# A change to a kernel

A Trainium2 kernel in raw Bass. Each change is traced through the code before it is run; then its result is given, and at the end why.

## The inputs

From the reference program:

~~~python
D_MODEL = 1024
BATCH = 1
SEQ = 128
DEPTH = 2
DEC_BATCH = 1
DEC_SEQ = 512
PAST_LEN = 128
GRID_W = 64
D_MIX = D_MODEL
D_ATTN = D_MIX // 2
D_CONV = D_MIX - D_ATTN
N_HEADS = 4
HEAD_DIM = D_ATTN // (2 * N_HEADS)
V_DIM = 2 * HEAD_DIM
CONV_W = 3
D_FF = 2816
ROPE_BASE = 10000.0
EPS = 1e-6
Q_BLOCK = 128
N_MOD = 6
D_IN = 3 * D_ATTN + 3 * D_CONV
SPLITS = (D_ATTN, 2 * D_ATTN, 3 * D_ATTN, 3 * D_ATTN + D_CONV, 3 * D_ATTN + 2 * D_CONV)
kernel_name = 'hybrid_diffattn_shortconv_dit_step'
_drawn_inputs = setup_inputs
def setup_inputs(seed: int = 0) -> dict:
    key = jax.random.key(seed)
    ks = jax.random.split(key, 24)
    f32 = jnp.float32
    nrm = lambda k, shape, s: jax.random.normal(k, shape, f32) * s
    return {
        'x_prompt': nrm(ks[0], (BATCH, SEQ, D_MODEL), 1.0),
        'x_sample': nrm(ks[1], (DEC_BATCH, DEC_SEQ, D_MODEL), 1.0),
        'cache_k': nrm(ks[2], (DEC_BATCH, DEPTH, PAST_LEN, N_HEADS, 2, HEAD_DIM), 1.0),
        'cache_v': nrm(ks[3], (DEC_BATCH, DEPTH, PAST_LEN, N_HEADS, V_DIM), 1.0),
        'c': nrm(ks[4], (DEC_BATCH, D_MODEL), 1.0),
        'c_ctx': nrm(ks[5], (D_MODEL,), 1.0),
        'w_mod': nrm(ks[6], (DEPTH, D_MODEL, N_MOD * D_MODEL), D_MODEL ** -0.5),
        'b_mod': nrm(ks[7], (DEPTH, N_MOD * D_MODEL), 0.02),
        'norm1_g': 1.0 + nrm(ks[8], (DEPTH, D_MODEL), 0.02),
        'w_in': nrm(ks[9], (DEPTH, D_MODEL, D_IN), D_MODEL ** -0.5),
        'q_norm_g': 1.0 + nrm(ks[10], (DEPTH, HEAD_DIM), 0.02),
        'k_norm_g': 1.0 + nrm(ks[11], (DEPTH, HEAD_DIM), 0.02),
        'lambda_q1': nrm(ks[12], (DEPTH, HEAD_DIM), 0.1),
        'lambda_k1': nrm(ks[13], (DEPTH, HEAD_DIM), 0.1),
        'lambda_q2': nrm(ks[14], (DEPTH, HEAD_DIM), 0.1),
        'lambda_k2': nrm(ks[15], (DEPTH, HEAD_DIM), 0.1),
        'subln_g': 1.0 + nrm(ks[16], (DEPTH, V_DIM), 0.02),
        'conv_w': nrm(ks[17], (DEPTH, CONV_W, D_CONV), CONV_W ** -0.5),
        'conv_norm_g': 1.0 + nrm(ks[18], (DEPTH, D_CONV), 0.02),
        'w_out': nrm(ks[19], (DEPTH, D_MIX, D_MODEL), D_MIX ** -0.5),
        'norm2_g': 1.0 + nrm(ks[20], (DEPTH, D_MODEL), 0.02),
        'w_up': nrm(ks[21], (DEPTH, D_MODEL, 2 * D_FF), D_MODEL ** -0.5),
        'ffn_conv_w': nrm(ks[22], (DEPTH, CONV_W, 2 * D_FF), CONV_W ** -0.5),
        'w_down': nrm(ks[23], (DEPTH, D_FF, D_MODEL), D_FF ** -0.5),
    }
def setup_inputs(seed=0):
    import zlib
    import numpy as np
    out = dict(_drawn_inputs(seed))
    spreads = {}
    factors = {'norm1_g': 2.932,
     'q_norm_g': 8.0,
     'lambda_q1': 3.171,
     'lambda_q2': 4.166,
     'lambda_k2': 5.615,
     'subln_g': 6.35,
     'conv_norm_g': 5.401,
     'norm2_g': 3.163}
    for name, (base, spread) in spreads.items():
        noise = np.random.default_rng([zlib.crc32(name.encode()), seed]).standard_normal(out[name].shape)
        drawn = base * np.exp(spread * noise) if base else spread * noise
        out[name] = __import__('jax').numpy.asarray(drawn.astype(out[name].dtype))
    for name, factor in factors.items():
        out[name] = (out[name] * factor).astype(out[name].dtype)
    return out
~~~

## The kernel

This version passes the check below. Parts that the changes do not touch are left out, as marked.

~~~python
import math
from contextlib import ExitStack
import concourse.bass as bass
import numpy as np
from concourse import mybir
F32 = mybir.dt.float32
F32R = mybir.dt.float32r
ALU = mybir.AluOpType
ACT = mybir.ActivationFunctionType
AX = mybir.AxisListType
ds = bass.ds
P = 128
# ... lines 13 to 15 left out
SEQ, DEC, PAST = 128, 512, 128
NH, HD, VD = 4, 64, 128
D_ATTN = D_CONV = 512
FF = 2816
# ... lines 20 to 22 left out
SCALE = HD ** -0.5
# ... lines 24 to 26 left out
TOK_TILES = [C_PROMPT] + [C_SAMPLE + P * i for i in range(DEC // P)]
NT = len(TOK_TILES)
PIECES = [(C_PROMPT, SEQ, 0, C_PROMPT, 0), (C_SAMPLE, HALF - C_SAMPLE, 0, C_SAMPLE, 1),
          (HALF, C_SAMPLE + DEC - HALF, 1, 0, 1)]
TILE_CUTS = [(t, max(c0, h * HALF) - c0, min(c0 + P, (h + 1) * HALF) - max(c0, h * HALF), h, max(c0 - h * HALF, 0))
             for t, c0 in enumerate(TOK_TILES) for h in range(2) if max(c0, h * HALF) < min(c0 + P, (h + 1) * HALF)]
B_RMS = [(5, 6), (5, 6), (3, 4)]
B_SUM, C_SUM = 6, 400
N_KEY = PAST + DEC
TILE_SEQ = [0] + [1] * (DEC // P)
K_PROMPT, K_PAST, K_SAMPLE = 0, SEQ, SEQ + PAST
# ... lines 38 to 122 left out
ROUNDS = NH * NT
# ... lines 124 to 137 left out
def hybrid_step(nc, x_prompt, x_sample, cache_k, cache_v, c_sample, c_ctx, w_mod, b_mod, norm1_g, w_in, q_norm_g,
# ... lines 139 to 141 left out
    with ctx:
        def sb(name, shape, dt=F32, scope=None):
            return (scope or ctx).enter_context(nc.sbuf_tensor(name, shape, dt))
        def sem(name):
            return ctx.enter_context(nc.semaphore(name))
# ... lines 147 to 162 left out
        rope = sb("rope", [P, 2, 4, HD])
# ... lines 164 to 168 left out
        qkg = sb("qkg", [P, 2, DEPTH, HD])
        neglam = sb("neglam", [P, DEPTH])
        lam_s = sb("lam_s", [P, 4])
        eps = sb("eps", [P, 1])
        st8 = sb("st8", [P, 2, 8])
        mx = sb("mx", [P, 2, 2])
        nbias = sb("nbias", [P, 2, 2])
        sums = sb("sums", [P, 2, 2])
        rec = sb("rec", [P, 2, 2])
        ssq_o = sb("ssq_o", [P, ROUNDS])
        vrow = sb("vrow", [P, DEPTH, 3, P], scope=early)
        crow = sb("crow", [P, P], scope=early)
        brow = sb("brow", [1, 768], scope=early)
        lamb = sb("lamb", [P, 4, DEPTH, HD], scope=early)
        lamp = sb("lamp", [P, 2, DEPTH, HD], scope=early)
        xsq = sb("xsq", [P, NT, D], scope=early)
        early.close()
        mix = ExitStack()
        h_hi = sb("h_hi", [P, KT, T], F32R, scope=mix)
        h_lo = sb("h_lo", [P, KT, T], F32R, scope=mix)
        first = ExitStack()
# ... lines 190 to 195 stand in the diff
        v = sb("v", [P, 6, D_ATTN], scope=mix)
        pair = ExitStack()
        mod_p = sb("mod_p", [P, 2, SLOT], scope=pair)
        pair.close()
        cgb = sb("cgb", [P, 2, T], scope=mix)
        tap = tmp
        y = sb("y", [P, 4, T], scope=mix)
        sb("pair_rest", [P, 2 * SLOT - 6 * T], scope=mix)
        norm = ExitStack()
        hn = sb("hn", [P, 4, T], scope=norm)
        norm.close()
        prep = ExitStack()
        qraw = sb("qraw", [P, 2, D_ATTN], scope=prep)
        qn = sb("qn", [P, NT, D_ATTN], scope=prep)
        rt = sb("rt", [P, 2, D_ATTN], scope=prep)
        kc = sb("kc", [P, D_ATTN], scope=prep)
        prep.close()
        stage = ExitStack()
        xin = sb("xin", [P, NT, D], scope=stage)
        stage.close()
        att = ExitStack()
        probs = sb("probs", [P, 2, 2, N_KEY], scope=att)
        o = sb("o", [P, ROUNDS, VD], scope=att)
        att.close()
        mix.close()
        last_out = ExitStack()
        yo = sb("yo", [P, NT, D], scope=last_out)
        last_out.close()
        mlp = ExitStack()
        hc_hi = sb("hc_hi", [P, KH, 4, HALF], F32R, scope=mlp)
# ... lines 226 to 248 left out
        scores = ps[:, 2:5, :].rearrange("p b n -> p (b n)")
        probsT = ps[:, 5:7, :].rearrange("p b n -> p (b n)")
        tmp_h = tmp[:, :, :].rearrange("p a (b n) -> p (a b) n", n=HALF)
        xf = x[:, :, :].rearrange("p t n -> p (t n)")
        raw = raw_all[:, 0:2 * SLOT].rearrange("p (b n) -> p b n", b=2)
        raw_f = raw_all[:, :]
        raw_b = raw_all[:, :].rearrange("p (b n) -> p b n", n=BLK)
        whi_f, wlo_f = (t[:, :, :].rearrange("p b n -> p (b n)") for t in (w_hi, w_lo))
        whi_b, wlo_b = (t.rearrange("p (b n) -> p b n", n=BLK) for t in (whi_f, wlo_f))
        hb_hi, hb_lo = (t[:, :, :, :].rearrange("p k s n -> p k (s n)") for t in (hc_hi, hc_lo))
        hfv = hfull[:, :, :].rearrange("p k (h n) -> p k h n", h=2)
        mf = modv[:, :, :, :].rearrange("p v t s -> p (v t s)")
        raw_full = [sem("raw_full0"), sem("raw_full1")]
        pre_full = [sem("pre_full%d" % u) for u in range(MOD_PRE)]
        hi_done = [sem("hi_done0"), sem("hi_done1")]
        split_full = [sem("split_full0"), sem("split_full1")]
        unit_done = [sem("unit_done0"), sem("unit_done1")]
        mod_used = sem("mod_used")
        row_read, modT_full, mod_ready = sem("row_read"), sem("modT_full"), sem("mod_ready")
        c_in, small_in, rows_in, rope_full, xp_in, kv_in, out_done = (
            sem(s) for s in ("c_in", "small_in", "rows_in", "rope_full", "xp_in", "kv_in", "out_done"))
        part_in = [sem("part_in0"), sem("part_in1")]
# ... lines 271 to 277 stand in the diff
        lam_ready, lam_exp, cT_ready = sem("lam_ready"), sem("lam_exp"), sem("cT_ready")
        xT_full, xT_read = sem("xT_full"), sem("xT_read")
        x_ready, sq_ready, ssq_ready = sem("x_ready"), sem("sq_ready"), sem("ssq_ready")
        stat_full, rms_ready = sem("stat_full"), sem("rms_ready")
        sum_ready = sem("sum_ready")
        diag_ready, rb_full = sem("diag_ready"), sem("rb_full")
        tmp_ready, hh_ready, h_ready = sem("tmp_ready"), sem("hh_ready"), sem("h_ready")
        qkv_full, qkv_read, qsq_ready, qsum_ready, qrms_ready, qk_ready, qkT_full, qkT_read, v_ready = (
            sem(s) for s in ("qkv_full", "qkv_read", "qsq_ready", "qsum_ready", "qrms_ready", "qk_ready",
                             "qkT_full", "qkT_read", "v_ready"))
        nk_out = sem("nk_out")
        conv_full, cg_read, xb_read = sem("conv_full"), sem("cg_read"), sem("xb_read")
        qk_full, max_ready, exp_done, a_ready, aT_full, aT_ready, pv_full, o_read = (
            sem(s) for s in ("qk_full", "max_ready", "exp_done", "a_ready", "aT_full", "aT_ready", "pv_full",
                             "o_read"))
        orms_ready, on_ready, oT_full, oT_hi, oT_read, mix_ready = (
            sem(s) for s in ("orms_ready", "on_ready", "oT_full", "oT_hi", "oT_read", "mix_ready"))
        out_full = sem("out_full")
        xr_ready, hh2_ready, h2_ready, tsum_ready, thi_ready, t_ready = (
            sem(s) for s in ("xr_ready", "hh2_ready", "h2_ready", "tsum_ready", "thi_ready", "t_ready"))
# ... lines 298 to 330 left out
        def _(sp):
# ... lines 332 to 367 left out
            for l in range(DEPTH):
# ... lines 369 to 389 left out
                def mod_pair(h):
                    if h == 6:
                        sp.wait_ge(o_read, ROUNDS * (l + 1))
# ... lines 393 to 402 left out
                def gap_first():
                    sp.wait_ge(o_read, ROUNDS * (l + 1))
# ... lines 405 to 485 left out
                def down_block(c, q):
# ... lines 487 to 496 left out
                    k0 = l * (FF // P) + CH0[c]
                    sp.dma_start(raw[:, q % 2, 0:CHUNKS[c] * DW].rearrange("p (t n) -> p t n", n=DW),
                                 w_down_v[:, k0:k0 + CHUNKS[c], q * DW:(q + 1) * DW]).then_inc(dn_full[q % 2], 16)
# ... lines 500 to 517 left out
        def _(pool):
# ... lines 519 to 527 left out
            for i, src in enumerate((lambda_q1, lambda_k1, lambda_q2, lambda_k2, q_norm_g, k_norm_g)):
# ... lines 529 to 532 left out
            for l in range(DEPTH):
# ... lines 534 to 555 left out
                nc.gpsimd.tensor_tensor(w_lo[:, 1, :], raw[:, 1, :], w_hi[:, 1, :].bitcast(F32), ALU.subtract
                                        ).then_inc(split_full[1], 1)
                for k in range(POOL_FULL, KT):
                    pool.wait_ge(xr_ready, KT * l + k + 1)
                    part = hfull[:, k, C_PROMPT:C_PROMPT + SEQ]
# ... lines 561 to 587 left out
        def _(pe):
            mm = nc.tensor.matmul
            homes = {"p": (mod_p, modp_full), "t": (mod_t, modt_full), "x": (mod_x, modx_full)}
            def gemm(out, b, kt, width, col, mov_hi, mov_lo):
                wh = w_hi[:, b, 0:kt * width].rearrange("p (t n) -> p t n", n=width)
                wl = w_lo[:, b, 0:kt * width].rearrange("p (t n) -> p t n", n=width)
                for k in range(kt):
                    mm(out, wh[:, k, col:col + P], mov_hi(k), start=k == 0, stop=False)
                    mm(out, wh[:, k, col:col + P], mov_lo(k), start=False, stop=False)
                    ins = mm(out, wl[:, k, col:col + P], mov_hi(k), start=False, stop=k == kt - 1)
                return ins
            def mod_sum(l, h, u, b):
# ... lines 600 to 615 left out
                for part in range(2):
                    for q in range(4):
                        k = 4 * part + q
                        ins = mm(ps[QUAD * q:QUAD * (q + 1), sum_bank(l, h), u * UC:(u + 1) * UC], cT[:, k, :],
# ... lines 620 to 632 left out
            def stat(l, which, between=None):
                pe.wait_ge(ssq_ready, 3 * l + (1 + which))
                for last, part in enumerate((ssq, sq)):
# ... lines 636 to 639 left out
                    for t in range(NT):
                        c0 = C_SUM + NT * last + t
                        ins = mm(ps[:, B_SUM, c0:c0 + 1], part[:, TOK_TILES[t]:TOK_TILES[t] + P], ones[:, 0:1],
                                 start=True, stop=True)
                ins.then_inc(stat_full, 1)
            def spread(l, which, t0=0, t1=NT):
                for t, off, n, h, p0 in TILE_CUTS:
# ... lines 647 to 650 left out
                    ins = mm(ps[:, B_RMS[which][h], p0:p0 + n], ones[:, :], diag[:, t * P + off:t * P + off + n],
# ... lines 652 to 670 left out
            def x_sample(ks):
                for k in ks:
# ... lines 673 to 679 left out
            def idle_products(n):
                for _ in range(n):
                    mm(ps[:, 6, 0:P], ones[:, :], ones[:, :], start=True, stop=True)
# ... lines 683 to 707 left out
            mm(ps[:, 1, 0:256], ones[0:1, :], brow[0:1, 512:768], start=True, stop=True)
            mm(ps[:, 0, :], ones[0:1, :], brow[0:1, 0:512], start=True, stop=True).then_inc(setup_full, 1)
# ... lines 710 to 716 left out
            for l in range(DEPTH):
# ... lines 718 to 724 left out
                def qkv_step(b, t, i):
# ... lines 726 to 728 left out
                    mm(ps[:, t, :], h_hi[:, k, col:col + P], wh[:, i, :], start=k == 0, stop=False)
                    mm(ps[:, t, :], h_hi[:, k, col:col + P], wl[:, i, :], start=False, stop=False)
                    return mm(ps[:, t, :], h_lo[:, k, col:col + P], wh[:, i, :], start=False, stop=k == KT - 1)
# ... lines 732 to 804 left out
                for p in range(1, 3):
                    pe.wait_ge(split_full[0], l * SPLIT_SLOT + 2 + p)
                    for t in range(NT):
# ... lines 808 to 811 left out
                        if t:
                            pe.wait_ge(qkT_read, 11 * l + NT * (p - 1) + t)
                        elif p > 1:
                            pe.wait_ge(qkT_read, 11 * l + NT * (p - 1) + 1)
# ... lines 816 to 821 left out
                        qkv_unit(1, t)
                        pair_steps(2 * p + 1, 1, t)
                def conv_half(i):
                    n = C_U + i // 4
                    b, tile, h = n % 2, (i % 4) // 2, i % 2
                    if i % 4 == 0:
                        pe.wait_ge(split_full[b], usable(l, n))
                    if i >= 2:
                        j = i - 2
                        if (j // 4) % 3 == 0:
                            pe.wait_ge(cg_read, 8 * l + (4 * (j // 12) + j % 4 + 1))
                        else:
                            pe.wait_ge(xb_read, 16 * l + (8 * (j // 12) + (j % 12) - 4 + 1))
                    ins = gemm(ps[:, h, 0:HALF], b, KT, UC, tile * P,
                               lambda k: h_hi[:, k, h * HALF:(h + 1) * HALF],
                               lambda k: h_lo[:, k, h * HALF:(h + 1) * HALF])
                    ins.then_inc(unit_done[b] if i % 4 == 3 else conv_full, 1)
                def qk_scores(i):
                    hd, t = divmod(i, NT)
                    if i:
# ... lines 842 to 860 stand in the diff
                def transposes(i):
                    pe.wait_ge(a_ready, ROUNDS * l + (i + 1))
                    if i:
                        pe.wait_ge(aT_ready, ROUNDS * l + i)
                    for j in range(len(key_tiles(i))):
                        ins = nc.tensor.transpose(probsT[:, j * P:(j + 1) * P], probs[:, i % 2, 0, j * P:(j + 1) * P],
                                                  ident[:, :])
                    ins.then_inc(aT_full, 1)
                def pv(i):
                    pe.wait_ge(aT_ready, ROUNDS * l + (i + 1))
                    if i:
                        pe.wait_ge(o_read, ROUNDS * l + i)
                    else:
                        pe.wait_ge(mod_ready, MOD_LAYER_G * l + (MOD_PRE_G + 6))
                    tiles, hd = key_tiles(i), i // NT
                    for j, kt in enumerate(tiles):
                        ins = mm(ps[:, 7, 0:VD], aT[:, j * P:(j + 1) * P], v[:, kt, hd * VD:(hd + 1) * VD],
                                 start=j == 0, stop=j == len(tiles) - 1)
                    ins.then_inc(pv_full, 1)
                pe.wait_ge(v_ready, NT * l + 2)
                pe.wait_ge(v_in, 16 * l + 16)
                for i in range(HALVES):
# ... lines 883 to 886 left out
                    if i < ROUNDS:
                        qk_scores(i)
                    if 2 <= i < ROUNDS + 2:
                        pv(i - 2)
                    if 1 <= i < ROUNDS + 1:
                        transposes(i - 1)
                pe.wait_ge(on_ready, l + 1)
                for t in range(NT):
                    if t == 3:
                        stat(l, 1)
                    for hd in range(NH):
                        ins = nc.tensor.transpose(ps[:, OT_BANKS[t], hd * P:(hd + 1) * P], o[:, hd * NT + t, :],
                                                  ident[:, :])
                    ins.then_inc(oT_full, 1)
                def out_unit(n, b):
                    def chain(j, h, k0=0, k1=KT):
# ... lines 903 to 905 left out
                        for k in range(k0, k1):
# ... lines 907 to 909 left out
                            mm(out, wh[:, k, :], hh, start=k == 0, stop=False)
                            mm(out, wh[:, k, :], hl, start=False, stop=False)
                            ins = mm(out, wl[:, k, :], hh, start=False, stop=k == KT - 1)
# ... lines 913 to 943 left out
                pe.wait_ge(o_read, ROUNDS * l + ROUNDS)
# ... lines 945 to 955 left out
                def gate_tile(g, k):
                    wh, wl = (half[:, g, :].rearrange("p (s t n) -> p s t n", s=2, n=P) for half in (w_hi, w_lo))
                    for s in range(2):
                        for h in range(2):
                            out = ps[:, B_GATE[g][s][h], 0:HALF]
                            hh, hl = (half[:, k % KH, (B21 if k >= KH else B11) + h, :] for half in (hc_hi, hc_lo))
                            mm(out, wh[:, s, k, :], hh, start=k == 0, stop=False)
                            mm(out, wh[:, s, k, :], hl, start=False, stop=False)
                            ins = mm(out, wl[:, s, k, :], hh, start=False, stop=k == KT - 1)
# ... lines 965 to 979 left out
                def product(b, part, bank, first):
                    out = ps[:, bank, 0:HALF]
                    hh, hl, slot = (hc_hi, hc_lo, part) if part < T1 else (ht_hi, ht_lo, part - T1)
                    for k in range(KH):
                        c0 = BLK * b + P * k
                        mm(out, whi_f[:, c0:c0 + P], hh[:, k, slot, :], start=first and k == 0, stop=False,
                           skip_group_check=not first)
                        mm(out, whi_f[:, c0:c0 + P], hl[:, k, slot, :], start=False, stop=False,
                           skip_group_check=not first)
                        ins = mm(out, wlo_f[:, c0:c0 + P], hh[:, k, slot, :], start=False, stop=k == KH - 1,
# ... lines 990 to 1029 left out
                def down(c, m, k0, k1):
# ... lines 1031 to 1033 left out
                    for h in range(2):
                        out = ps[:, down_banks(c, m)[h], 0:HALF]
                        for k in range(k0, k1):
                            gh, gl = (gg[:, k, i, h * HALF:(h + 1) * HALF] for i in range(2))
                            mm(out, wh[:, k, :], gh, start=k == 0, stop=False)
                            mm(out, wh[:, k, :], gl, start=False, stop=False)
                            ins = mm(out, wl[:, k, :], gh, start=False, stop=k == kf - 1)
# ... lines 1041 to 1075 left out
        def _(act):
            A = nc.scalar.activation
            def rows(l, h):
# ... lines 1079 to 1086 left out
                A(mod_row[:, :], ps[:, sum_bank(l, h), :], ACT.Copy).then_inc(row_read, 1)
# ... lines 1088 to 1119 left out
            def split_hi_of(l, n, i=None, size=SLOT):
# ... lines 1121 to 1125 left out
                A(w_hi[:, b, 0:size], raw[:, b, 0:size], ACT.Copy).then_inc(hi_done[b], 1)
            def second_part_hi():
                act.wait_ge(part_in[1], 16)
                A(w_hi[:, 0, 2 * QC:4 * QC], raw[:, 0, 2 * QC:4 * QC], ACT.Copy).then_inc(hi_done[0], 1)
            act.wait_ge(setup_full, 3)
            A(vecs[:, 1, :], ps[:, 6, 0:V_N], ACT.Copy)
            act.wait_ge(setup_full, 4)
            A(qkg[:, :, :, :].rearrange("p a l n -> p (a l n)"), ps[:, 1, 0:256], ACT.Copy)
            A(lamb[:, :, :, :].rearrange("p a l n -> p (a l n)"), ps[:, 0, :], ACT.Copy).then_inc(rows_copied, 1)
            rows(None, 0)
            for j in range(2):
                act.wait_ge(part_in[0], 16)
                A(w_hi[:, 0, j * QC:(j + 1) * QC], raw[:, 0, j * QC:(j + 1) * QC], ACT.Copy).then_inc(part_hi, 1)
            for l in range(DEPTH):
# ... lines 1140 to 1143 left out
                def norm_hi(k):
                    for s, (c0, n) in enumerate(((C_PROMPT, SEQ), (C_SAMPLE, DEC))):
# ... lines 1146 to 1171 left out
                def qk_copy(n):
                    bank = 5 if n == 0 else 6 - (n - 1) % NT % 2
                    if n == 0:
                        dst = kT[:, :, K_PAST:K_PAST + P]
                    elif n <= NT:
                        dst = qT[:, :, (n - 1) * P:n * P]
                    else:
                        t = n - 1 - NT
                        c0 = K_PROMPT if t == 0 else K_SAMPLE + (t - 1) * P
                        dst = kT[:, :, c0:c0 + P]
                    act.wait_ge(qkT_full, 11 * l + (n + 1))
                    A(dst, ps[:, bank, :].rearrange("p (s n) -> p s n", n=P), ACT.Copy).then_inc(qkT_read, 1)
                def item(p, t):
# ... lines 1185 to 1192 left out
                    A(qraw[:, n % 2, :], ps[:, t, :], ACT.Copy).then_inc(qkv_read, 1)
# ... lines 1194 to 1197 left out
                    A(st8[:, n % 2, :], st8[:, n % 2, :], ACT.Sqrt, bias=eps[:, :], scale=1.0 / HD
# ... lines 1199 to 1201 left out
                for p in range(3):
                    for t in range(NT):
                        if t == NT - 1 and p:
                            rows(l, 2 * p)
                        if p > 1 or p == 1 and (l or t > 1):
                            qk_copy(1 + (p - 1) * NT + t)
                    if p:
                        split_hi(2 * p + 2)
                    for t in range(2 if p == 0 else 0, NT):
                        if t == NT - 1 and p:
                            rows(l, 2 * p + 1)
                        if t == 2 and p == 0 and l == 0:
                            rows(l, 1)
                        if t == NT - 1 and p == 0:
                            qk_copy(0)
                        if t == NT - 1:
                            split_hi(2 * p + 3)
                        if p < 2:
                            item(p, t)
                            continue
                        if t < NT - 1:
                            act.wait_ge(qkv_full, 12 * l + (4 * p + t + 1))
# ... lines 1224 to 1231 stand in the diff
                        if i % 4 == 3:
                            act.wait_ge(unit_done[unit % 2], done(l, C_U + unit))
                        else:
                            act.wait_ge(conv_full, 18 * l + (3 * unit + i % 4 + 1))
                        A(cgb[:, tile, h * HALF:(h + 1) * HALF], ps[:, h, 0:HALF], ACT.Copy).then_inc(cg_read, 1)
                    if 1 <= i < ROUNDS + 1:
                        w = P if (i - 1) % NT == 0 else N_KEY
                        act.wait_ge(aT_full, ROUNDS * l + i)
                        A(aT[:, 0:w], probsT[:, 0:w], ACT.Copy).then_inc(aT_ready, 1)
                    if i < ROUNDS:
                        w = P if i % NT == 0 else N_KEY
                        if i == 0:
                            act.wait_ge(nk_out, 16 * l + 16)
                            act.wait_ge(out_done, 16 * l + 16)
                        act.wait_ge(max_ready, ROUNDS * l + (i + 1))
                        for s in range(2):
                            ins = A(probs[:, i % 2, s, 0:w], scores[:, s * N_KEY:s * N_KEY + w], ACT.Exp,
                                    bias=nbias[:, i % 2, s:s + 1], scale=SCALE,
                                    accum_out=sums[:, i % 2, s:s + 1])
                        ins.then_inc(exp_done, 1)
                    if 2 <= i < ROUNDS + 2:
                        r = i - 2
                        act.wait_ge(pv_full, ROUNDS * l + (r + 1))
                        A(o[:, r, :], ps[:, 7, 0:VD], ACT.Copy)
# ... lines 1256 to 1259 left out
                    if 2 <= i < ROUNDS + 2:
                        if r == ROUNDS - 1:
# ... lines 1262 to 1264 left out
                for t in range(NT):
                    c0 = TOK_TILES[t]
                    act.wait_ge(oT_full, NT * l + (t + 1))
                    A(h_hi[:, 0:4, c0:c0 + P], ps[:, OT_BANKS[t], :].rearrange("p (s n) -> p s n", n=P), ACT.Copy,
# ... lines 1269 to 1272 left out
                for h in range(2):
                    for k in range(4):
                        act.wait_ge(tmp_ready, NORMED * l + (NORM1 + 4 * h + k + 1))
                        for c0, n, hf, p0, s in PIECES:
                            if hf == h:
                                ins = A(h_hi[:, 4 + k, c0:c0 + n], tmp_h[:, k, p0:p0 + n], ACT.Copy)
# ... lines 1279 to 1294 left out
                def h_full(k):
                    act.wait_ge(xr_ready, KT * l + k + 1)
                    for c0, n, s in ((C_PROMPT, SEQ, 0), (C_SAMPLE, DEC, 1))[0 if k < POOL_FULL else 1:]:
# ... lines 1298 to 1300 left out
                def h_high(k):
# ... lines 1302 to 1305 left out
                    A(hb_hi[:, k % KH, base:base + T], hfull[:, k, :], ACT.Copy).then_inc(hh2_ready, 1)
# ... lines 1307 to 1312 left out
                def combo_hi(part, kh, h, order):
                    act.wait_ge(tsum_ready, 4 * l + order)
                    A(t_part(part, 0), hfv[:, KH * kh:KH * (kh + 1), h, :], ACT.Copy).then_inc(thi_ready, 1)
                def gate_copy(j):
                    act.wait_ge(unit_done[j], done(l, G_U + j))
                    u = (ub, ub_held)[j]
                    for s in range(2):
                        b0, b1 = B_GATE[j][s]
                        if b1 == b0 + 1:
                            ins = A(u[:, s, :].rearrange("p (h n) -> p h n", h=2), ps[:, b0:b1 + 1, 0:HALF],
                                    ACT.Copy)
                        else:
                            A(u[:, s, 0:HALF], ps[:, b0, 0:HALF], ACT.Copy)
                            ins = A(u[:, s, HALF:T], ps[:, b1, 0:HALF], ACT.Copy)
                    ins.then_inc(gate_read, 1)
                def c21(g):
# ... lines 1329 to 1331 left out
                    A(ub[:, 1, 0:HALF], ps[:, BANKS[bank_set(g)][0], 0:HALF], ACT.Copy, scale=-1.0
                      ).then_inc(c21_ready, 1)
                def centre(g, s):
# ... lines 1335 to 1343 left out
                    A(cen[:, s, :], u[:, s, :], ACT.Copy, scale=vecs[:, l, w:w + 1]).then_inc(cen_ready, 1)
# ... lines 1345 to 1347 left out
                def gate_hi(g):
# ... lines 1349 to 1354 left out
                    A(gg[:, g - CH0[c], 0, :], gt[:, :], ACT.Copy).then_inc(gh_ready, 1)
                def up_split_hi(g, i):
# ... lines 1357 to 1363 left out
                    if i == 3:
                        b = a22_block(g)
                        act.wait_ge(blk_full[b], loaded(l, g, b))
                        A(whi_f[:, 6 * BLK:7 * BLK], raw_f[:, b * BLK:(b + 1) * BLK], ACT.Copy).then_inc(up_hi[3], 1)
# ... lines 1368 to 1379 left out
                    A(whi_b[:, 2 * i:2 * (i + 1), :], src, ACT.Copy).then_inc(up_hi[i], 1)
                def down_split_hi(c, q):
# ... lines 1382 to 1388 left out
                    A(w_hi[:, q % 2, 0:w], raw[:, q % 2, 0:w], ACT.Copy).then_inc(dn_hi[q % 2], 1)
                def snapshot(g, dst, bank, product, read, ready):
# ... lines 1391 to 1393 left out
                    A(dst[:, :], ps[:, bank, 0:HALF], ACT.Copy).then_inc(ready, 1)
# ... lines 1395 to 1462 left out
            for j in range(2 * NT):
                act.wait_ge(yT_full, j + 1)
                kh, t = divmod(j, NT)
                A(yo[:, t, kh * 512:(kh + 1) * 512], ps[:, YT_BANKS[j], :], ACT.Copy).then_inc(yT_read, 1)
        @block.vector
        def _(dve):
# ... lines 1469 to 1509 left out
            for j in range(2):
                dve.wait_ge(xT_full, j + 1)
                V.tensor_copy(x[:, 4 * j:4 * j + 4, C_PROMPT:C_PROMPT + SEQ],
                              ps[:, j, :].rearrange("p (t n) -> p t n", n=P)).then_inc(xT_read, 1)
            for k in range(KT):
                dve.wait_ge(xT_full, k + 3)
                V.tensor_copy(x[:, k, C_SAMPLE:C_SAMPLE + DEC], ps[:, (2 + k) % 5, :]).then_inc(xT_read, 1)
# ... lines 1517 to 1539 left out
            def split_lo_of(l, n, i=None, size=SLOT):
                b = n % 2
                dve.wait_ge(hi_done[b], at(l * SPLIT_SLOT + (n // 2 + 1), i))
                V.tensor_tensor(w_lo[:, b, 0:size], raw[:, b, 0:size], w_hi[:, b, 0:size].bitcast(F32),
                                ALU.subtract).then_inc(split_full[b], 1)
# ... lines 1545 to 1554 left out
            def first_part_lo(j):
                dve.wait_ge(part_hi, j + 1)
                V.tensor_tensor(w_lo[:, 0, j * QC:(j + 1) * QC], raw[:, 0, j * QC:(j + 1) * QC],
                                w_hi[:, 0, j * QC:(j + 1) * QC].bitcast(F32), ALU.subtract).then_inc(part_lo, 1)
            first_part_lo(0)
            first_post(0)
            for l in range(DEPTH):
                def split_lo(n, i=None, size=SLOT):
                    split_lo_of(l, n, i, size)
                def gains(vec, gain_col, k0=0, k1=KT):
                    V.scalar_tensor_tensor(out=gain[:, k0:k1, :], in0=modv[:, vec + 1, k0:k1, :], scalar=1.0,
                                           in1=vecs[:, l, gain_col + k0:gain_col + k1].unsqueeze(2).broadcast_to(
                                               [P, k1 - k0, 2]), op0=ALU.add, op1=ALU.mult)
                def reciprocals(which):
                    reciprocals_of(l, which)
                def second_part_lo():
                    dve.wait_ge(hi_done[0], 1)
                    part = slice(2 * QC, 4 * QC)
                    V.tensor_tensor(w_lo[:, 0, part], raw[:, 0, part], w_hi[:, 0, part].bitcast(F32), ALU.subtract
                                    ).then_inc(split_full[0], 1)
                def norm_pair(k0):
# ... lines 1576 to 1581 left out
                    def low(k, s):
                        c0, n = ((C_PROMPT, SEQ), (C_SAMPLE, DEC))[s]
                        dve.wait_ge(hh_ready, 2 * k + s + 1)
                        V.scalar_tensor_tensor(
                            out=h_lo[:, k, c0:c0 + n], in0=hn[:, k % 4, c0:c0 + n], scalar=modv[:, 0, k, s:s + 1],
                            in1=h_hi[:, k, c0:c0 + n].bitcast(F32), op0=ALU.add, op1=ALU.subtract
                            ).then_inc(h_ready, 1)
                    if k0 == 0:
                        dve.wait_ge(rb_full, NT)
                    scaled(k0, PIECES[0:1])
                    scaled(k0, PIECES[1:])
                    low(k0, 0)
                    scaled(k0 + 1, PIECES[0:1])
                    low(k0, 1)
                    scaled(k0 + 1, PIECES[1:])
                    if k0 == 0:
                        first_part_lo(1)
                    low(k0 + 1, 0)
                    low(k0 + 1, 1)
                    dve.drain()
                def norm_tiles(k0, k1):
                    dve.wait_ge(rb_full, 3 * NT * l + NT)
                    for i in range(k0, k1 + 1):
# ... lines 1605 to 1613 left out
                        if i >= k0 + 1:
                            k = i - 1
                            for s, (c0, n) in enumerate(((C_PROMPT, SEQ), (C_SAMPLE, DEC))):
                                dve.wait_ge(hh_ready, NORMED * l + 2 * k + s + 1)
                                V.scalar_tensor_tensor(
                                    out=h_lo[:, k, c0:c0 + n], in0=hn[:, k % 4, c0:c0 + n],
                                    scalar=modv[:, 0, k, s:s + 1], in1=h_hi[:, k, c0:c0 + n].bitcast(F32),
                                    op0=ALU.add, op1=ALU.subtract).then_inc(h_ready, 1)
                    dve.drain()
                def rope_tables():
                    dve.wait_ge(mod_used, MOD_LAYER * l + MOD_PRE + 1)
                    dve.wait_ge(rope_full, 16)
                    for a in range(2):
                        g4 = qkg[:, a, l, :].unsqueeze(1).broadcast_to([P, 4, HD])
# ... lines 1628 to 1650 left out
                else:
# ... lines 1652 to 1664 left out
                    V.tensor_tensor(neglam[:, :], lam_s[:, DEPTH:2 * DEPTH], lam_s[:, 0:DEPTH], ALU.subtract)
# ... lines 1666 to 1671 left out
                def groups(ap):
                    return ap.rearrange("p (g n) -> p g n", n=HD)
# ... lines 1674 to 1677 left out
                for p in range(3):
# ... lines 1679 to 1681 left out
                    for t in range(NT if p < 2 else 0):
# ... lines 1683 to 1696 left out
                        V.tensor_tensor(groups(q), groups(q),
                                        st8[:, n % 2, :].unsqueeze(2).broadcast_to([P, 8, HD]), ALU.mult)
                        dve.drain()
                        if t < NT - 1:
                            group_sums(n + 1)
                        if t == 0:
                            V.tensor_tensor(groups(qn[:, 0, :]), groups(q),
                                            qkg[:, p, l, :].unsqueeze(1).broadcast_to([P, 8, HD]), ALU.mult
                                            ).then_inc(qk_ready, 1)
                            continue
                        V.tensor_tensor(groups(rt[:, 0, :]), groups(q),
                                        rope_q[:, p, 0, t - 1, :].unsqueeze(1).broadcast_to([P, 8, HD]), ALU.mult)
                        for m in range(2):
                            def member(ap, m):
                                return ap.rearrange("p (a m n) -> p a m n", m=2, n=16)[:, :, m, :]
                            sn = member(rope_q[:, p, 1, t - 1, :], m).unsqueeze(1).broadcast_to([P, 8, 2, 16])
                            V.tensor_tensor(member(rt[:, 1, :], m).rearrange("p (g a) n -> p g a n", a=2),
                                            member(q, 1 - m).rearrange("p (g a) n -> p g a n", a=2), sn, ALU.mult)
                        dve.drain()
                        V.tensor_tensor(qn[:, t, :], rt[:, 0, :], rt[:, 1, :], ALU.add).then_inc(qk_ready, 1)
# ... lines 1717 to 1722 stand in the diff
                    if 1 <= i < ROUNDS + 1:
                        r = (i - 1) % 2
                        w = P if (i - 1) % NT == 0 else N_KEY
                        dve.wait_ge(exp_done, ROUNDS * l + i)
                        V.reciprocal(rec[:, r, :], sums[:, r, :])
                        dve.drain()
                        V.tensor_tensor(rec[:, r, 1:2], rec[:, r, 1:2], neglam[:, l:l + 1], ALU.mult)
                        V.tensor_scalar(probs[:, r, 0, 0:w], probs[:, r, 0, 0:w], rec[:, r, 0:1], None, ALU.mult)
                        dve.drain()
                        V.scalar_tensor_tensor(out=probs[:, r, 0, 0:w], in0=probs[:, r, 1, 0:w],
                                               scalar=rec[:, r, 1:2], in1=probs[:, r, 0, 0:w], op0=ALU.mult,
                                               op1=ALU.add).then_inc(a_ready, 1)
                    if i == ROUNDS + 2:
                        dve.wait_ge(orms_ready, l + 1)
                        V.reciprocal(ssq_o[:, :], ssq_o[:, :])
                        dve.drain()
                        V.tensor_tensor(o[:, :, :], o[:, :, :],
                                        ssq_o[:, :].unsqueeze(2).broadcast_to([P, ROUNDS, VD]),
                                        ALU.mult).then_inc(on_ready, 1)
                    if kind:
                        if i % 4 == 3:
                            dve.wait_ge(unit_done[unit % 2], done(l, C_U + unit))
                        else:
                            dve.wait_ge(conv_full, 18 * l + (3 * unit + i % 4 + 1))
                        cols = slice(h * HALF, (h + 1) * HALF)
                    z = cgb[:, tile, :]
                    if kind == 1:
                        dve.wait_ge(cg_read, 8 * l + (4 * pair + i % 4 + 1))
                        V.tensor_tensor(z[:, cols], ps[:, h, 0:HALF], z[:, cols], ALU.mult).then_inc(xb_read, 1)
                    elif kind == 2:
                        k = 2 * pair + tile
                        V.tensor_tensor(y[:, k, cols], ps[:, h, 0:HALF], tap[:, tile, cols], ALU.mult
                                        ).then_inc(xb_read, 1)
                    if i < ROUNDS:
                        w = P if i % NT == 0 else N_KEY
                        dve.wait_ge(qk_full, ROUNDS * l + (i + 1))
                        V.reduce_max(mx[:, i % 2, :],
                                     scores[:, 0:2 * N_KEY].rearrange("p (s n) -> p s n", s=2)[:, :, 0:w], AX.X)
# ... lines 1761 to 1766 stand in the diff
                        def cw(j):
                            w = V_CONV + 4 * j + 2 * pair + tile
                            return vecs[:, l, w:w + 1]
                        dve.drain()
                        V.tensor_scalar(tap[:, tile, :], z, cw(1), None, ALU.mult)
                        for j, off in ((0, 0), (2, 2)):
                            dve.drain()
                            V.scalar_tensor_tensor(out=tap[:, tile, 1:T - 1], in0=z[:, off:off + T - 2],
                                                   scalar=cw(j), in1=tap[:, tile, 1:T - 1], op0=ALU.mult, op1=ALU.add)
                        dve.drain()
                    elif kind == 2 and h:
                        dve.drain()
                        if k == 0:
                            V.tensor_tensor(ssq[:, :], y[:, k, :], y[:, k, :], ALU.mult)
                        else:
                            ins = V.tensor_tensor(sq[:, :], y[:, k, :], y[:, k, :], ALU.mult)
                            if k == 3:
                                ins.then_inc(ssq_ready, 1)
                            dve.drain()
# ... lines 1786 to 1788 left out
                for t in range(NT):
                    c0 = TOK_TILES[t]
                    dve.wait_ge(oT_hi, NT * l + (t + 1))
                    V.scalar_tensor_tensor(out=h_lo[:, 0:4, c0:c0 + P],
# ... lines 1793 to 1795 left out
                                           op0=ALU.mult, op1=ALU.subtract).then_inc(oT_read, 1)
# ... lines 1797 to 1799 left out
                for h in range(2):
                    dve.wait_ge(rb_full, 3 * NT * l + (NT + (NT if h else 3)))
                    segs = [(c0, n, p0) for c0, n, hf, p0, s in PIECES if hf == h]
                    for i in range(4 + LAG):
# ... lines 1804 to 1810 left out
                        if i >= LAG:
                            k = i - LAG
                            dve.wait_ge(hh_ready, NORMED * l + (NORM1 + 4 * h + k + 1))
                            for c0, n, p0 in segs:
                                ins = V.tensor_tensor(h_lo[:, 4 + k, c0:c0 + n], tmp_h[:, k, p0:p0 + n],
                                                      h_hi[:, 4 + k, c0:c0 + n].bitcast(F32), ALU.subtract)
# ... lines 1817 to 1857 left out
                for i in range(KT + 2):
# ... lines 1859 to 1866 left out
                    if i >= 2:
# ... lines 1868 to 1870 left out
                        V.tensor_tensor(hb_lo[:, k % KH, base:base + T], hfull[:, k, :],
                                        hb_hi[:, k % KH, base:base + T].bitcast(F32), ALU.subtract
# ... lines 1873 to 1875 left out
                def combo_lo(part, src, order):
                    dve.wait_ge(thi_ready, 4 * l + order)
                    V.tensor_tensor(t_part(part, 1), src, t_part(part, 0).bitcast(F32), ALU.subtract
# ... lines 1879 to 1898 left out
                def gate_lo(g):
                    c = chunk_of(g)
                    dve.wait_ge(gh_ready, N_GATE * l + g + 1)
                    V.tensor_tensor(gg[:, g - CH0[c], 1, :], gt[:, :], gg[:, g - CH0[c], 0, :].bitcast(F32),
                                    ALU.subtract).then_inc(g_ready, 1)
                def up_split_lo(g, i):
                    dve.wait_ge(up_hi[i], su(l, g) + 1)
                    if i == 3:
                        b = a22_block(g)
                        V.tensor_tensor(wlo_b[:, 6, :], raw_b[:, b, :], whi_b[:, 6, :].bitcast(F32), ALU.subtract
# ... lines 1909 to 1911 left out
                    V.tensor_tensor(wlo_b[:, pair, :], raw_b[:, pair, :] if i else first_pair(g),
                                    whi_b[:, pair, :].bitcast(F32), ALU.subtract).then_inc(up_lo[i], 1)
                def down_split_lo(c, q):
                    dve.wait_ge(dn_hi[q % 2], dq(l, c, q) + 1)
                    w = CHUNKS[c] * DW
                    V.tensor_tensor(w_lo[:, q % 2, 0:w], raw[:, q % 2, 0:w], w_hi[:, q % 2, 0:w].bitcast(F32),
                                    ALU.subtract).then_inc(dn_lo[q % 2], 1)
# ... lines 1919 to 1924 left out
                def c22(g):
# ... lines 1926 to 1928 left out
                    V.scalar_tensor_tensor(out=ub[:, 1, HALF:T], in0=ps[:, BANKS[bank_set(g)][0], 0:HALF],
                                           scalar=-1.0, in1=p5[:, :], op0=ALU.mult, op1=ALU.subtract
# ... lines 1931 to 1940 left out
                V.tensor_tensor(h11, h11, h12, ALU.subtract).then_inc(tsum_ready, 1)
                V.tensor_tensor(h12, h22, h12, ALU.subtract).then_inc(tsum_ready, 1)
                dve.drain()
                V.scalar_tensor_tensor(out=h22, in0=h11, scalar=-1.0, in1=h22, op0=ALU.mult, op1=ALU.subtract
# ... lines 1945 to 1947 left out
                V.scalar_tensor_tensor(out=h21, in0=h22, scalar=-1.0, in1=h21, op0=ALU.mult, op1=ALU.subtract
# ... lines 1949 to 2028 left out
                    down_add(c, 6)
                    square_sum(6)
                    down_add(c, 7)
def _tables():
    half = HD // 2
    nf = HD // 4
    inv = (10000.0 ** (-np.arange(nf, dtype=np.float32) / nf)).astype(np.float32)
    tok = np.arange(DEC)
    ang = np.concatenate([np.tile(pos.astype(np.float32)[:, None] * inv[None], (1, 2))
                          for pos in (tok // GRID_W, tok % GRID_W)], axis=1)
    sign = np.tile(np.repeat(np.float32([-1, 1]), nf), 2)
    both = np.stack([np.cos(ang), np.sin(ang) * sign]).astype(np.float32)
    assert both.shape == (2, DEC, 2 * half)
    return {"ident": np.eye(P, dtype=np.float32),
            "rope": np.ascontiguousarray(both.reshape(2, DEC // P, P, HD).transpose(2, 0, 1, 3))}
_INS = ['x_prompt', 'x_sample', 'cache_k', 'cache_v', 'c', 'c_ctx', 'w_mod', 'b_mod', 'norm1_g', 'w_in', 'q_norm_g',
        'k_norm_g', 'lambda_q1', 'lambda_k1', 'lambda_q2', 'lambda_k2', 'subln_g', 'conv_w', 'conv_norm_g', 'w_out',
        'norm2_g', 'w_up', 'ffn_conv_w', 'w_down']
_OUTS = [(1, SEQ, D), (1, DEC, D), (1, DEPTH, SEQ, NH, 2, HD), (1, DEPTH, SEQ, NH, VD)]
# ... lines 2048 to 2054 stand in the diff
        a = np.ascontiguousarray(inputs[name] if name in inputs else tables[name])
        arrays[f"in_{name}_dram"] = a
        args.append(nc.dram_tensor(f"in_{name}_dram", a.shape, mybir.dt.from_np(a.dtype), kind="ExternalInput").ap())
    for i, shape in enumerate(_OUTS):
        args.append(nc.dram_tensor(f"out_{i}_dram", shape, F32, kind="ExternalOutput").ap())
    hybrid_step(nc, *args)
    r = _run(nc, [arrays], core_ids=[0])
    return tuple(r.results[0][f"out_{i}_dram"] for i in range(len(_OUTS)))
~~~

## The check

Each version is built for the chip and then run in the instruction-level simulator with its race detector on. The run must end, and the outputs must be finite and agree with the reference within bounds. A version can fail by a data race, a semaphore race, a deadlock, NaN or inf, wrong values, a read of memory that it has not written, or a refusal by the build. The simulator fills memory that was never written with NaN and refuses most reads of bytes that still belong to an earlier tile.

## Change 1, to the kernel above

~~~diff
--- before.py
+++ after.py
@@ -190,6 +190,8 @@
         mod_q = sb("mod_q", [P, 4, SLOT], scope=first)
         first.close()
         aT = sb("aT", [P, N_KEY], scope=mix)
+        qs = [sb("qs_hi", [P, DEC], F32R, scope=mix), sb("qs_lo", [P, DEC], F32R, scope=mix)]
+        ks = [sb("ks_hi", [P, N_KEY], F32R, scope=mix), sb("ks_lo", [P, N_KEY], F32R, scope=mix)]
         rope_q = sb("rope_q", [P, 2, 2, 4, HD], scope=mix)
         qT = sb("qT", [P, NH, NT * P], scope=mix)
         kT = sb("kT", [P, NH, K_SAMPLE + DEC], scope=mix)
@@ -271,7 +273,7 @@
         part_hi, part_lo = sem("part_hi"), sem("part_lo")
         id_in, rows_copied, halves_ready = sem("id_in"), sem("rows_copied"), sem("halves_ready")
         xs_in = [sem("xs_in0"), sem("xs_in1")]
-        bank3_first = sem("bank3_first")
+        bank3_first, head_hi, head_lo = sem("bank3_first"), sem("head_hi"), sem("head_lo")
         sq_added, y_out = sem("sq_added"), sem("y_out")
         const_ready, silu_c, setup_full, setup_read = (sem("const_ready"), sem("silu_c"), sem("setup_full"),
                                                        sem("setup_read"))
@@ -842,19 +844,25 @@
                         pe.wait_ge(exp_done, ROUNDS * l + i)
                     else:
                         pe.wait_ge(qkT_read, 11 * l + 11)
-                    for s in range(2):
-                        if t == 0:
-                            parts, k0 = [(0, SEQ)], K_PROMPT
-                        else:
-                            parts, k0 = ([(512, N_KEY), (0, 512)], [(384, N_KEY), (0, 384)])[s], K_PAST
-                        for j, (a, e) in enumerate(parts):
-                            if s and j:
-                                pe.wait_ge(bank3_first, (ROUNDS - NH) * l + (hd * (NT - 1) + t))
-                            ins = mm(scores[:, s * N_KEY + a:s * N_KEY + e],
-                                     qT[s * HD:(s + 1) * HD, hd, t * P:(t + 1) * P],
-                                     kT[s * HD:(s + 1) * HD, hd, k0 + a:k0 + e], start=True, stop=True)
-                            if s == 0 and j == 0 and t:
-                                ins.then_inc(bank3_first, 1)
+                    if t == 0:
+                        for s in range(2):
+                            ins = mm(scores[:, s * N_KEY:s * N_KEY + SEQ],
+                                     qT[s * HD:(s + 1) * HD, hd, 0:P],
+                                     kT[s * HD:(s + 1) * HD, hd, K_PROMPT:K_PROMPT + SEQ], start=True, stop=True)
+                        ins.then_inc(qk_full, 1)
+                        return
+                    if t == 1:
+                        pe.wait_ge(head_lo, NH * l + hd + 1)
+                    for j, parts in enumerate((((512, N_KEY), (384, N_KEY)), ((0, 512), (0, 384)))):
+                        for n, (ql, kl) in enumerate(((0, 0), (0, 1), (1, 0))):
+                            for s, (a, e) in enumerate(parts):
+                                if s and j and n == 0:
+                                    pe.wait_ge(bank3_first, (ROUNDS - NH) * l + (hd * (NT - 1) + t))
+                                ins = mm(scores[:, s * N_KEY + a:s * N_KEY + e],
+                                         qs[ql][s * HD:(s + 1) * HD, (t - 1) * P:t * P],
+                                         ks[kl][s * HD:(s + 1) * HD, a:e], start=n == 0, stop=n == 2)
+                                if s == 0 and j == 0 and n == 2:
+                                    ins.then_inc(bank3_first, 1)
                     ins.then_inc(qk_full, 1)
                 def key_tiles(i):
                     return [0] if i % NT == 0 else [1, 2, 3, 4, 5]
@@ -1224,8 +1232,17 @@
                         else:
                             act.wait_ge(unit_done[1], done(l, 2 * p + 1))
                         A(v[:, t + (t > 0), :], ps[:, t, :], ACT.Copy).then_inc(v_ready, 1)
+                def head_split_hi(hd):
+                    act.wait_ge(qkT_read, 11 * l + 11)
+                    if hd:
+                        act.wait_ge(qk_full, ROUNDS * l + NT * hd)
+                    act.wait_ge(head_lo, NH * l + hd)
+                    A(qs[0][:, :], qT[:, hd, P:NT * P], ACT.Copy)
+                    A(ks[0][:, :], kT[:, hd, K_PAST:K_PAST + N_KEY], ACT.Copy).then_inc(head_hi, 1)
                 for i in range(HALVES):
                     unit, tile, h = i // 4, (i % 4) // 2, i % 2
+                    if i < ROUNDS and i % NT == 0:
+                        head_split_hi(i // NT)
                     if unit % 3 == 0:
                         if i == 12:
                             act.wait_ge(xb_read, 16 * l + 8)
@@ -1717,6 +1734,11 @@
                     if p == 2:
                         split_lo(7)
                 mod_post(l, 5)
+                def head_split_lo(hd):
+                    dve.wait_ge(head_hi, NH * l + hd + 1)
+                    V.tensor_tensor(qs[1][:, :], qT[:, hd, P:NT * P], qs[0][:, :].bitcast(F32), ALU.subtract)
+                    V.tensor_tensor(ks[1][:, :], kT[:, hd, K_PAST:K_PAST + N_KEY], ks[0][:, :].bitcast(F32),
+                                    ALU.subtract).then_inc(head_lo, 1)
                 for i in range(HALVES):
                     unit, tile, h = i // 4, (i % 4) // 2, i % 2
                     pair, kind = divmod(unit, 3)
@@ -1761,6 +1783,8 @@
                         dve.drain()
                         V.tensor_scalar(nbias[:, i % 2, :], mx[:, i % 2, :], -SCALE, None, ALU.mult
                                         ).then_inc(max_ready, 1)
+                    if i < ROUNDS and i % NT == 0:
+                        head_split_lo(i // NT)
                     if unit and i % 4 == (2 if kind == 1 else 1):
                         split_lo(C_U + unit + 1)
                     if kind == 1 and h:
@@ -2048,7 +2072,8 @@
 def kernel(**inputs):
     import concourse.bacc as _bacc
     from concourse.bass_utils import run_bass_kernel_spmd as _run
-    nc = _bacc.Bacc("TRN2", target_bir_lowering=False, num_devices=1)
+    nc = _bacc.Bacc("TRN2", target_bir_lowering=False, num_devices=1,
+                     dynamic_dma_scratch_size=2048)
     tables = _tables()
     arrays, args = {}, []
     for name in _INS + ["ident", "rope"]:
~~~

### Trace

1. The hunks, in order.
 - SBUF: `qs` is a pair of [P, 512] F32R tiles and `ks` a pair of [P, 640] F32R tiles, in `mix` after `aT`. Everything later in `mix` moves up.
 - Semaphores `head_hi` and `head_lo` are added.
 - PE `qk_scores`: t = 0 keeps the fp32 product; t > 0 becomes three F32R products in a new order over banks 2 to 4, with `bank3_first` moved.
 - ACT gains `head_split_hi`, called at i = 0, 5, 10, 15.
 - DVE gains `head_split_lo`, called in the same iterations after `max_ready`.
 - `Bacc` gets `dynamic_dma_scratch_size=2048`.

2. Space. Growth per partition is 2·512·4 + 2·640·4 = 4096 + 5120 = 9216 bytes. The Trainium skill gives 16 KiB per partition as the DMA scratch taken from 224 KiB. Going to 2048 bytes releases 14336, which exceeds 9216. The full total cannot be formed from the printed lines, but the balance falls by 5120 bytes. The smaller scratch serves DMAs issued from GpSimd; those lines are left out, so whether any needs a larger ring is not settled.

3. Overlays. Does a moved buffer meet another owner? `h_hi` and `h_lo` stay put. `mod_q` begins where `aT` begins and now also covers `qs` and `ks`. The splits wait `qkT_read` at 11, which follows the rope work, and `rope_tables` begins with `dve.wait_ge(mod_used, MOD_LAYER * l + MOD_PRE + 1)`. `cgb`, `y` and `pair_rest` move together with `mod_p`, so that pairing holds. `prep`, `stage` and `att` move as one.
 The buffers of `mlp` do not move, so they meet the `mix` buffers at other offsets. The span `aT` to `v` grows at its far end, so a fixed buffer lying inside that span stays inside. A fixed buffer further out could now lie under `cgb` or `y`. The homes of `mod_t` and `mod_x` are left out (lines 226 to 248), so this is not decided here.

4. Operand shapes. `qT[:, hd, P:NT * P]` is columns 128 to 640 of 640, width 512, equal to `qs`. `kT[:, hd, K_PAST:K_PAST + N_KEY]` is 128 to 768 of 768, width 640, equal to `ks`. For t = 1 the stationary slice is 0:128 and for t = 4 it is 384:512. Key slices a:e start at `K_PAST`, as the old `k0 + a` did. ACT Copy into an F32R tile and DVE subtract with `.bitcast(F32)` match how `w_hi` and `w_lo` are made. Both SBUF inputs of the subtracts start at partition 0, so the different-quadrant hang the skill describes does not arise.

5. PSUM for t > 0. `scores` spans banks 2, 3 and 4. With s·640 + a:
 - j = 0, s = 0: columns 512:640, bank 3, 0 to 128.
 - j = 0, s = 1: 1024:1280, bank 4.
 - j = 1, s = 0: 0:512, bank 2.
 - j = 1, s = 1: 640:1024, bank 3, 128 to 512.
 s = 0 sits in partitions 0 to 63 and s = 1 in 64 to 127, so they are different row tiles. The Trainium skill's PSUM page says two row tiles may not write one bank at once. Only bank 3 is shared, and the second user waits `bank3_first`, raised by the n = 2 product of s = 0, j = 0, the last of its group. MATMULs complete in program order by the TensorE page, so the earlier n = 0, 1 are also finished.

6. Accumulation bits. Could one group's `start` clear another's bits? During j = 0 the open groups are in banks 3 and 4; during j = 1 in banks 2 and 3. The bank-3 group of s = 0 has had `stop` before s = 1 starts there. The clear covers only bits and whole banks, and nothing further accumulates onto the first columns. Each group has `start` at n = 0 and `stop` at n = 2. The order is sound.

7. `bank3_first` counts. One increment per round with t > 0: 4 per head, 16 per layer. The wait is 16·l + 4·hd + t. At l = 0, hd = 0, t = 1 it is 1; at hd = 2, t = 3 it is 11; at l = 1, hd = 3, t = 4 it is 32. Each equals the increments made so far including this round's.

8. `qk_full` counts. The t = 0 branch increments and returns; the other path increments once at its end. `ins` there is the j = 1, n = 2, s = 1 product, the last issued, so all products have finished. Each round still gives one increment.

9. First head, l = 0. ACT waits `qkT_read` at 11, the sum of `qk_copy` for n = 0 to 10, all earlier on ACT. `head_lo` at 0 is met. It writes `qs[0]`, `ks[0]` and raises `head_hi` to 1. ACT is strict FIFO and the increment rides the second copy. DVE in iteration 0 raises `max_ready`, then waits `head_hi` at 1, writes both low tiles, and raises `head_lo` to 1 on the second. PE at i = 1 waits `head_lo` at 1 before reading any of the four. Every byte is written before its first read.

10. Next head, i = 5. ACT waits `qk_full` at 5, that is rounds 0 to 4 finished on PE, and `head_lo` at 1, so neither PE nor DVE still reads the old high tiles. DVE writes the low tiles after `head_hi` at 2, which carries that same order, and after its own `qk_full` wait at 6. PE reads at i = 6 after `head_lo` at 2. Last head of layer 1, i = 15: ACT waits 35 on `qk_full` and 7 on `head_lo`; PE at t = 1 waits 8. These agree.

11. Is there a cycle? ACT at i = 5 needs `qk_full` 5, but its own exp of round 4 already needed `max_ready` 5, which follows it. DVE needs `qk_full` 6; PE round 5 is t = 0 and needs only `exp_done` 5, already issued by ACT. Then DVE needs `head_hi` 2, raised at the head of ACT's iteration 5, before any wait on DVE work of that iteration. PE in iteration 5 runs `pv(3)` and `transposes(4)`; `a_ready` 5 comes from DVE before `max_ready`. PE round 6 needs `head_lo` 2 after that. The later `split_lo` on DVE only comes after the new subtracts. No ring closes.

12. Reuse across layers. `qT` and `kT` are now also read by DVE. In layer 1 ACT rewrites them; ACT has by then waited on `max_ready` and `a_ready`-driven `aT_full` values of rounds after 16, which follow DVE's subtracts of head 3. The new tiles are last read by PE in round 19, before `o_read` reaches 20·(l + 1), which `mod_pair(6)` and `gap_first` require.

13. Neighbours on DVE and values. The subtracts read what ACT wrote, under a semaphore, and write tiles no DVE instruction reads; the next head's subtracts rewrite them behind `head_hi`, which ACT raises after its `head_lo` wait, so no drain is missing. Numerically, hi·hi + hi·lo + lo·hi is the scheme of `gemm`; only lo·lo is lost. The large `q_norm_g` factor of 8 raises the logits, but the relative loss stays of the second order. The dropped old loop took no other wait with it.

14. Forecast. No printed line shows a fault. The riskiest new access is PE's write of bank 3 by s = 1 while the other row tile might be there, and `pe.wait_ge(bank3_first, ...)` closes it. What remains open is the fixed `mlp` homes against the moved `mix` buffers and the smaller DMA scratch, neither printed. A pass is expected.

Verdict before the run: it passes the check (chance of passing: 80 in 100).

### Result

The version failed with a data race.

~~~text
RaceCondition: Single-core race (core 0)
WRITE(rope_q) without proper synchronization with prior op READ(mod_q) which is PE instruction #258, but this WRITE is only synchronized with PE instructions through #254.
Prior Instruction I-1782 :  PE Matmult out=[dt.float32@ps_set+397056:[[4096, 32], [1, 256]]] in=[dt.float32@mod_q_set+2816:[[8192, 128], [1, 256]], dt.float32@cT_set+96:[[256, 128], [1, 32]]] start_tensor_calc=True stop_tensor_calc=False tile_size=(128, 32) tile_position=(0, 96) 
Current Instruction I-15647 : DVE TensorTensor wait:S[rope_full]>=16 out=[dt.float32@rope_q_set:[[1024, 128], [1, 256]]] in=[dt.float32@rope_set:[[512, 128], [1, 256]], dt.float32@qkg_set:[[256, 128], [0, 4], [1, 64]]] op=AluOpType.mult 
~~~

## Trying a fix

The message sets DVE's first `rope_q` write, behind `rope_full`, against PE #258 reading `mod_q` elements 2816 to 3071; DVE is ordered only through PE #254. The row step 8192 makes `SLOT` 2048, so that read lies in slot 1. `rope_q` began 640 elements after the start of `aT`, wholly in slot 0. The added tiles take 512 + 512 + 640 + 640 = 2304, so it now begins at 2944 in slot 1, while `rope_tables` still waits `MOD_LAYER * l + MOD_PRE + 1`, likely the count for slot 0's use. The `qs` and `ks` lines before `rope_q` set it off. The repair must keep that write out of slot 1 or make it wait for that slot's reads. Raising the count could close a ring in left-out code; declaring the four tiles after `v` restores `rope_q`, `qT`, `kT` and `v` together.

~~~diff
--- before.py
+++ after.py
@@ -191,10 +191,10 @@
         first.close()
         aT = sb("aT", [P, N_KEY], scope=mix)
-        qs = [sb("qs_hi", [P, DEC], F32R, scope=mix), sb("qs_lo", [P, DEC], F32R, scope=mix)]
-        ks = [sb("ks_hi", [P, N_KEY], F32R, scope=mix), sb("ks_lo", [P, N_KEY], F32R, scope=mix)]
         rope_q = sb("rope_q", [P, 2, 2, 4, HD], scope=mix)
         qT = sb("qT", [P, NH, NT * P], scope=mix)
         kT = sb("kT", [P, NH, K_SAMPLE + DEC], scope=mix)
         v = sb("v", [P, 6, D_ATTN], scope=mix)
+        qs = [sb("qs_hi", [P, DEC], F32R, scope=mix), sb("qs_lo", [P, DEC], F32R, scope=mix)]
+        ks = [sb("ks_hi", [P, N_KEY], F32R, scope=mix), sb("ks_lo", [P, N_KEY], F32R, scope=mix)]
         pair = ExitStack()
         mod_p = sb("mod_p", [P, 2, SLOT], scope=pair)
~~~

`rope_q` again covers elements 640 to 1663, inside slot 0, so the unchanged `mod_used` wait covers it. The new tiles begin at 10368, past the 8192 elements of `mod_q`, and no count or space total changes. `mod_p`, `cgb`, `y` and the later tiles stay 2304 elements further out, as in the failing version. A second race there against a fixed tile in left-out lines, hidden until now, is the main risk. Chance of passing: 70 in 100.

The patched version passed the check.

The run confirms that with the four tiles after `v` no race remains in the simulator; it was not run on a chip. The patch cures the fault, adds no wait and gives up no part of the change. The message shows that the old count stops short of the read in slot 1. That it covers slot 0, and that a higher one could close a ring, were inferences about left-out lines; the pass supports the first for the bytes of `rope_q` and does not test the second. Declaring the tiles directly after `rope_q` would also keep it in slot 0, untested.

## Why change 1 failed

The deciding rule comes from the code and the message: a wait for a count of finished units licenses reuse of only the bytes whose reads are all done by that count. `mod_q` is closed before `aT` is allocated, so `aT` and its successors take over its bytes, and nothing but such waits orders the two owners. Before the change the position of `rope_q` protected it. The race matters on a chip too: the Trainium skill's architecture page calls unsynchronised access by independent engines a real hazard. Wrong values on a chip: not run.

The trace in hindsight. Step 3 went wrong. It cited `dve.wait_ge(mod_used, MOD_LAYER * l + MOD_PRE + 1)` as closing the reuse of `mod_q`, without asking which of the four slots this count releases, and never computed the new start of `rope_q`.

The declarations print 2560 bytes of `aT`, and step 2 had already summed 9216 added bytes, so `rope_q` moves from byte 2560 to 11776. `conv_half` has `gemm` read `KT` times two P-column tiles of a slot, 2048 elements or 8192 bytes, and the message's row step shows that this is a whole slot, so byte 11776 lies past the first one. A wait with `+ 1` beside a four-slot tile should have prompted that sum before the run.

Step 3's remark that the span from `aT` to `v` "grows at its far end" is true of its extent but hid what moves inside it: the insertion comes directly after `aT`, so `rope_q`, `qT`, `kT` and `v` all shift.

Step 14 inherited the error: it said that no printed line shows a fault, took the bank 3 write for the riskiest new access, and left the reuse of `mod_q` off its list of what remains open. The scratch and `mlp` concerns were left open there; the patched version keeps the smaller scratch and the later tiles' shift, and passed.

To carry over. When a tile is inserted before others in a scope that reuses a closed multi-slot buffer, recompute each shifted tile's byte range and check that the waits before its first write release every slot it now covers.
